# A change to a kernel

A Trainium2 kernel in raw Bass. Each change is traced through the code before it is run; then its result is given, and at the end why.

## The inputs

From the reference program:

~~~python
D_MODEL = 1024
BATCH = 1
SEQ = 256
DEPTH = 2
FOX_HEADS = 8
FOX_DIM = 64
DSA_HEADS = 8
DSA_DIM = 64
IDX_HEADS = 8
IDX_DIM = 32
DSA_MAX_TOPK = 256
RET_HEADS = 4
RET_QK_DIM = 64
RET_V_DIM = 128
RET_CHUNK = 128
Q_BLOCK = 128
FFN_HIDDEN = ((8 * D_MODEL + 3 * 256 - 1) // (3 * 256)) * 256
ROPE_THETA = 10000.0
NORM_EPS = 1e-6
FOX_W = FOX_HEADS * FOX_DIM
DSA_W = DSA_HEADS * DSA_DIM
RET_QK_W = RET_HEADS * RET_QK_DIM
RET_V_W = RET_HEADS * RET_V_DIM
N_BRANCH = 3
IN_SIZES = (FOX_W, FOX_W, FOX_W, FOX_HEADS,
            DSA_W, DSA_DIM, DSA_DIM, IDX_HEADS * IDX_DIM, IDX_DIM, IDX_HEADS,
            RET_QK_W, RET_QK_W, RET_V_W, RET_V_W,
            N_BRANCH * D_MODEL)
IN_COLS = sum(IN_SIZES)
kernel_name = 'hybrid_fox_dsa_retention_block'
_drawn_inputs = setup_inputs
def setup_inputs(seed: int = 0) -> dict:
    key = jax.random.key(seed)
    ks = jax.random.split(key, 17)
    def nrm(k, shape, scale):
        return jax.random.normal(k, shape, jnp.float32) * scale
    res_scale = (2.0 * DEPTH) ** -0.5
    return {
        'x': nrm(ks[0], (BATCH, SEQ, D_MODEL), 1.0),
        'ln1_g': 1.0 + nrm(ks[1], (DEPTH, D_MODEL), 0.05),
        'w_in': nrm(ks[2], (DEPTH, D_MODEL, IN_COLS), D_MODEL ** -0.5),
        'fox_b_f': 3.0 + nrm(ks[3], (DEPTH, FOX_HEADS), 0.5),
        'fox_q_norm': 1.0 + nrm(ks[4], (DEPTH, FOX_DIM), 0.05),
        'fox_k_norm': 1.0 + nrm(ks[5], (DEPTH, FOX_DIM), 0.05),
        'dsa_q_norm': 1.0 + nrm(ks[6], (DEPTH, DSA_DIM), 0.05),
        'dsa_k_norm': 1.0 + nrm(ks[7], (DEPTH, DSA_DIM), 0.05),
        'ret_out_norm': 1.0 + nrm(ks[8], (DEPTH, RET_HEADS, RET_V_DIM), 0.05),
        'w_fox_out': nrm(ks[9], (DEPTH, FOX_W, D_MODEL), FOX_W ** -0.5),
        'w_dsa_out': nrm(ks[10], (DEPTH, DSA_W, D_MODEL), DSA_W ** -0.5),
        'w_ret_out': nrm(ks[11], (DEPTH, RET_V_W, D_MODEL), RET_V_W ** -0.5),
        'w_o': nrm(ks[12], (DEPTH, D_MODEL, D_MODEL), D_MODEL ** -0.5 * res_scale),
        'ln2_g': 1.0 + nrm(ks[13], (DEPTH, D_MODEL), 0.05),
        'w_ffn_in': nrm(ks[14], (DEPTH, D_MODEL, 2 * FFN_HIDDEN), D_MODEL ** -0.5),
        'w_ffn_out': nrm(ks[15], (DEPTH, FFN_HIDDEN, D_MODEL), FFN_HIDDEN ** -0.5 * res_scale),
    }
def setup_inputs(seed=0):
    import zlib
    import numpy as np
    out = dict(_drawn_inputs(seed))
    spreads = {}
    factors = {'fox_q_norm': 8.0,
     'fox_k_norm': 8.0,
     'dsa_q_norm': 8.0,
     'dsa_k_norm': 8.0,
     'ret_out_norm': 4.727}
    for name, (base, spread) in spreads.items():
        noise = np.random.default_rng([zlib.crc32(name.encode()), seed]).standard_normal(out[name].shape)
        drawn = base * np.exp(spread * noise) if base else spread * noise
        out[name] = jnp.asarray(drawn.astype(out[name].dtype))
    for name, factor in factors.items():
        out[name] = (out[name] * factor).astype(out[name].dtype)
    return out
~~~

## The kernel

This version passes the check below. Parts that the changes do not touch are left out, as marked.

~~~python
import numpy as np
import concourse.bass as bass
from concourse import mybir
from contextlib import ExitStack
D, SEQ, DEPTH, P = 1024, 256, 2, 128
T = SEQ // P
H, HD, IH, ID, RH, RV = 8, 64, 8, 32, 4, 128
FF = 2816
TOPK = 64
EPS = 1e-6
FV, ZB, FF_, DQ, DV, IQ, IW = 1024, 1536, 1536, 1544, 2120, 2184, 2472
ZC, RQ, RVC, RG, ZG = 2480, 2480, 2992, 3504, 4016
IN_COLS = ZG + 3 * D
NEG, TAKEN, TAKEN_CUT = -1e30, -3e38, -2e38
COL = 512
RING = 4
FF_TILES = FF // 256
LEAD = 3
TILE_COLS = (1536, 2048, 0, 512, 1024, 2560, 3072, 3584) + tuple(range(ZG, IN_COLS, COL))
NARROW = 7
U_IN, U_BR, U_WO = 0, 56, 68
U_FI, U_FO, UNITS = 76, 120, 144
SLOT_UNITS = UNITS // RING
BRANCH_GATE = (1, 0, 2)
WO_UNITS = ((0, 0), (0, 1), (1, 0), (1, 1), (0, 2), (0, 3), (1, 2), (1, 3))
def rope_and_masks():
    f = np.float32
    pos = np.arange(SEQ, dtype=f)
    def rope(half):
        inv = (f(10000.0) ** (-np.arange(half, dtype=f) / f(half))).astype(f)
        ang = (pos[:, None] * inv[None]).astype(f).astype(np.float64)
        c, s = np.cos(ang).astype(f), np.sin(ang).astype(f)
        both = np.concatenate([c, c, -s, s], 1)
        return both.reshape(T, P, 2, 2 * half).transpose(1, 2, 0, 3).reshape(P, -1)
# ... lines 35 to 45 left out
RETQK_SCALE = 64 ** -0.5
C_ID, C_UPTO, C_ONES, C_MASK, C1_COLS = 0, 128, 256, 384, 640
R_COS64, R_SIN64, R_COS32, R_SIN32, R_DECAY = 0, 128, 256, 320, 384
C2_COLS = R_DECAY + RH * 3 * P
G_FQ, G_FK, G_DQ, G_DK, G_RET, G_B, G_COLS = 0, 64, 128, 192, 256, 768, 776
TQ_IDX, TQ_DSA, TQ_RET, TQ_COLS = 0, 384, 1024, 1536
T_BLOCKS = [(0, 1), (2,), (3, 4), (5, 6), (7,), (8, 9), (10, 11)]
B_IK, B_DQ, B_DK, B_RQ, B_RK = 2, 3, 7, 8, 10
S_N1, S_YT, S_MG, S_N2, S_HID, SPLITS = 0, 4, 10, 14, 18, 29
def tile_width(tile):
    return ZG - TILE_COLS[tile] if tile == NARROW else COL
def schedule():
    steps, units = [], iter(range(U_FI + 4))
    def unit(count=1):
        for _ in range(count):
            u = next(units)
            steps.append(("unit", u))
            if u % 4 == 0 and 4 <= u <= U_BR:
                steps.append(("evac", u // 4 - 1))
            if U_BR + 2 <= u <= U_WO and u % 2 == 0:
                steps.append(("branch", (u - U_BR) // 2 - 1))
    def add(*more):
        steps.extend(more)
    add(("n1", 0), ("n1", 1))
    unit()
    add(("n1", 2), ("n1", 3), ("rms", 0))
    unit(8)
    add(("forget", 0), ("irope", 0))
    unit()
    add(("dsums", 0), ("t", 0), ("t", 1))
    unit()
    add(("cum", 0), ("idx", 0), ("idx", 1))
    unit()
# ... lines 79 to 98 left out
    add(("fnorm", 0))
    unit(2)
    for r in range(4, 8):
        add(("pick", r))
        unit()
    add(("picked", 0), ("t", 5), ("t", 6), ("ds", 0))
    unit()
    def heads(kind, extra):
        for h in range(H):
            if kind == "f" and h % 2 and h < H - 1:
                add(("fT", h // 2 + 1))
            if h < H - 1:
                add((kind + "s", h + 1))
            add((kind + "p", h))
            add(*extra.get(h, ()))
            unit()
            add((kind + "o", h))
    heads("d", {4: [("heads_out", 0)]})
    add(("rs", 0), ("rs", 1))
    unit()
    add(("ro", 0), ("ro", 1), ("heads_out", 1), ("rs", 2), ("rs", 3))
    unit()
    add(("ro", 2), ("ro", 3), ("fT", 0), ("fs", 0))
    unit()
    add(("yt", 0), ("yt", 1))
    heads("f", {4: [("heads_out", 2)]})
# ... lines 125 to 158 left out
        elif name in ("idx", "ds", "fs", "rs"):
            order.append((name, n, n % 2))
        elif name in ("dp", "fp"):
            order.append((name, n, 2))
        elif name in ("do", "fo") and n % 4 == 0:
# ... lines 164 to 174 left out
SCHEDULE = schedule()
PLAN, BANK_USES = small_bank_plan(SCHEDULE)
def last_unit(tile):
    if tile < 14:
        return 4 * tile + 3
    if tile < 20:
        return U_BR + 2 * (tile - 14) + 1
    if tile < 22:
        return U_WO + (5, 7)[tile - 20]
    if tile < 33:
        return U_FI + 4 * (tile - 22) + 3
    return U_FO + 12 * (tile - 33) + 11
DVE_LINKS, POOL_LINKS = 50, 10
def build(nc, x, w_in, w_fox_out, w_dsa_out, w_ret_out, w_o, w_ffn_in, w_ffn_out,
# ... lines 189 to 191 left out
    ALU, ACT, AX = mybir.AluOpType, mybir.ActivationFunctionType, mybir.AxisListType
    ds = bass.ds
    with ExitStack() as ctx:
        def sb(name, shape, dt=f32):
            return ctx.enter_context(nc.sbuf_tensor(name, shape, dt))
        def sem(name):
            return ctx.enter_context(nc.semaphore(name))
        x_sb = sb("x_sb", [P, T, D])
# ... lines 200 to 205 left out
        con = sb("con", [P, C1_COLS])
        rope = sb("rope", [P, C2_COLS])
# ... lines 208 to 210 left out
        lncols = sb("lncols", [P, 2 * DEPTH * 8])
        lncol = sb("lncol", [P, 2, 8])
# ... lines 213 to 236 left out
        def at(name, shape, word, dt=f32):
            return nc.alloc_sbuf_tensor_at(name, shape, dt, offset=arena_at + 4 * word)
        z_a = at("z_a", [P, T, ZB], 0)
        fT = at("fT", [HD + 2, 2, 2, 2, SEQ], T * ZB)
# ... lines 241 to 245 left out
              for b, word in enumerate((tT_at, 0, T * ZB))]
        hT_hi = at("hT_hi", [P, FF // P, SEQ], 0, f32r)
        hT_lo = at("hT_lo", [P, FF // P, SEQ], FF // P * SEQ, f32r)
        pool_tmp = gates[:, :, 2 * D:2 * D + 2 * RH * HD].rearrange("p t (h d) -> p t h d", h=2 * RH)
        sig_rg = qa[:, :, :, :].rearrange("p t h d -> p (t h d)")[:, 0:T * COL].rearrange("p (t c) -> p t c", t=T)
        gated = qa[:, :, :, :].rearrange("p t h d -> p (t h d)")[:, T * COL:2 * T * COL].rearrange("p (t c) -> p t c", t=T)
        scr = nrm[:, :, :].rearrange("p t c -> p (t c)")
        acc = ctx.enter_context(nc.psum_tensor("acc", [P, 4, COL], f32))
        small = ctx.enter_context(nc.psum_tensor("small", [P, 4, COL], f32))
        consts_in = sem("consts_in")
        gain_in = sem("gain_in")
        resid = sem("resid")
        loaded = [sem(f"loaded{s}") for s in range(RING)]
        rounded = sem("rounded")
        split = sem("split")
        used = sem("used")
        z_ready = sem("z_ready")
        branch_taken = sem("branch_taken")
        small_full = [sem(f"small_full{b}") for b in range(4)]
        tr_hi, tr_split = sem("tr_hi"), sem("tr_split")
        x_squared, x_rstd = sem("x_squared"), sem("x_rstd")
        heads_squared, heads_ssq, heads_rstd = sem("heads_squared"), sem("heads_ssq"), sem("heads_rstd")
# ... lines 268 to 277 left out
        param_ready = sem("param_ready")
        dve_order, act_order, pool_order = sem("dve_order"), sem("act_order"), sem("pool_order")
        ln_tp, ln_cols = sem("ln_tp"), sem("ln_cols")
        stored = sem("stored")
        carried = sem("carried")
        def full_at(layer, name, j):
            bank, k = PLAN[name, j]
            return small_full[bank], layer * BANK_USES[bank] + k + 1
# ... lines 286 to 296 left out
        def bank_free(layer, name, j):
            b, k = PLAN[name, j]
            before = next(step for step, place in PLAN.items() if place == (b, k - 1))
            return released(layer, *before)
        def own_wait(eng):
            eng.sem_inc(carried, 1)
        def tile_done(layer, tile, more=0):
            return used, layer * UNITS + more + RING + last_unit(tile) + 1
        def bank(name, j):
            return small[:, PLAN[name, j][0], :]
        block = ctx.enter_context(nc.Block())
        @block.sync
        def _(sp):
            sp.dma_start(con[:], table1).then_inc(consts_in, 16)
            sp.dma_start(x_sb[:], x.rearrange("b (t p) d -> p (b t) d", p=P)).then_inc(resid, 16)
            for n, g in enumerate((ln1_g, ln2_g)):
                sp.dma_start(lnrows[n * 8 * DEPTH:(n + 1) * 8 * DEPTH, :],
                             g.rearrange("l (k p) -> (l k) p", p=P)).then_inc(consts_in, 16)
            sp.dma_start(rope[:], table2).then_inc(consts_in, 16)
            def unit(layer, u, slot, dst, src):
                sp.wait_ge(split, layer * UNITS + u + 1)
                if u == 8:
                    own_wait(sp)
                sp.dma_start(dst, src).then_inc(loaded[slot], 16)
            def rows(w, layer, r, col, cols, k=2):
                return w[ds(layer, 1), r * P:(r + k) * P, col:col + cols] \
                    .rearrange("a (k p) n -> p (a k) n", p=P)
            with sp.Fori(0, DEPTH) as layer:
                for tile in range(14):
                    for u in range(4):
                        cols = tile_width(tile)
                        unit(layer, 4 * tile + u, u, raw[:, u, :, 0:cols],
                             rows(w_in, layer, 2 * u, TILE_COLS[tile], cols))
                for b, w in enumerate((w_dsa_out, w_fox_out, w_ret_out)):
                    for ct in range(2):
                        for u in range(2):
                            n = U_BR + 4 * b + 2 * ct + u
                            unit(layer, n, n % RING, raw[:, n % RING], rows(w, layer, 2 * u, ct * COL, COL))
                for n, (ct, r) in enumerate(WO_UNITS):
                    unit(layer, U_WO + n, n % RING, raw[:, n % RING], rows(w_o, layer, 2 * r, ct * COL, COL))
                def ff_unit(n, u, s, more=0):
                    srcs = [w_ffn_in[ds(layer, 1), (2 * u + k) * P:(2 * u + k + 1) * P, :]
                            .rearrange("a p (g n) -> p (a g) n", g=2)[:, :, s] for k in range(2)]
                    sp.wait_ge(split, layer * UNITS + more + (U_FI + n * 4 + u + 1))
                    for k in range(2):
                        sp.dma_start(raw[:, u, k].rearrange("p (g n) -> p g n", g=2), srcs[k]) \
                            .then_inc(loaded[u], 16)
                for u in range(4):
                    ff_unit(0, u, slice(0, 256))
                with sp.Fori(0, 5) as i:
                    for n in (1, 2):
                        for u in range(4):
                            ff_unit(n, u, ds(i * 512 + n * 256, 256), i * 8)
                for ct in range(2):
                    for u in range(12):
                        k = 2 if u < 10 else 1
                        r = 2 * u if u < 11 else 21
                        n = U_FO + 12 * ct + u
                        unit(layer, n, n % RING, raw[:, n % RING, 0:k], rows(w_ffn_out, layer, r, ct * COL, COL, k))
            for t in range(T):
                sp.wait_ge(resid, 16 + 8 * DEPTH)
                sp.dma_start(out[0, t * P:(t + 1) * P, :], x_sb[:, t, :]).then_inc(stored, 16)
            sp.wait_ge(stored, 32)
        def loads_before(u):
            return u // RING + 1 + max(0, min(u, U_FO - 1) - U_FI + RING) // RING * (u >= U_FI)
        SLOT_LOADS = loads_before(UNITS - 1)
        assert SLOT_LOADS == SLOT_UNITS + FF_TILES
        @block.gpsimd
        def _(pool):
            links = [0]
            def link(ins, layer):
                links[0] += 1
                ins.then_inc(pool_order, 1)
                pool.wait_ge(pool_order, layer * POOL_LINKS + links[0] + 1)
            nc.gpsimd.memset(half[:], -0.5).then_inc(pool_order, 1)
            pool.wait_ge(pool_order, 1)
            pool.wait_ge(consts_in, 64)
            def rsqrt(layer, v, n, count, done, scaled=None):
                own_wait(pool)
                link(nc.gpsimd.tensor_scalar(v, v, 1.0 / count, EPS, ALU.mult, ALU.add), layer)
                op = nc.gpsimd.tensor_tensor(v, v, half[:, 0:n], ALU.pow)
                if scaled is not None:
                    link(op, layer)
                    own_wait(pool)
                    op = nc.gpsimd.tensor_scalar(scaled, scaled, HD ** -0.5, None, ALU.mult)
                op.then_inc(done, 1)
            with pool.Fori(0, DEPTH) as layer:
                pool.wait_ge(x_squared, 2 * layer + 1)
                rsqrt(layer, xssq[:], T, D, x_rstd)
                for n, (v, heads) in enumerate(((ssq_d, 9), (ssq_f, 2 * H))):
                    pool.wait_ge(heads_ssq, 2 * layer + n + 1)
                    rsqrt(layer, v[:].rearrange("p t h -> p (t h)"), T * heads, HD, heads_rstd, v[:, :, 0:H])
                pool.wait_ge(z_ready, layer * 14 + 7)
                rh = 2 * RH
                zr = z_c[:, :, RQ - ZC:RQ - ZC + rh * HD].rearrange("p t (h d) -> p t h d", h=rh)
                tr = tq[:, :, TQ_RET:TQ_COLS].rearrange("p t (h d) -> p t h d", h=rh)
                cos = rope[:, R_COS64:R_SIN64].rearrange("p (t d) -> p t d", t=T)
                sin = rope[:, R_SIN64:R_COS32].rearrange("p (t d) -> p t d", t=T)
                for t in range(T):
                    nc.gpsimd.tensor_tensor(tr[:, t], zr[:, t], cos[:, t].unsqueeze(1).broadcast_to([P, rh, HD]), ALU.mult)
                    for a in range(2):
                        b = 1 - a
                        last = nc.gpsimd.tensor_tensor(
                            pool_tmp[:, t, :, 32 * a:32 * a + 32], zr[:, t, :, 32 * b:32 * b + 32],
                            sin[:, t, 32 * a:32 * a + 32].unsqueeze(1).broadcast_to([P, rh, 32]), ALU.mult)
                    link(last, layer)
                    last = nc.gpsimd.tensor_tensor(tr[:, t], tr[:, t], pool_tmp[:, t], ALU.add)
                last.then_inc(ret_roped, 1)
                pool.wait_ge(sig_rg_ready, layer + 1)
                link(nc.gpsimd.tensor_tensor(sig_rg, sig_rg, z_c[:, :, RG - ZC:RG - ZC + COL], ALU.mult), layer)
                nc.gpsimd.tensor_tensor(sig_rg, sig_rg, gain[:, G_RET:G_RET + COL].unsqueeze(1)
                                        .broadcast_to([P, T, COL]), ALU.mult).then_inc(ret_gate, 1)
                pool.wait_ge(ret_out, 2 * layer + 2)
                rsqrt(layer, rssq[:].rearrange("p t h -> p (t h)"), T * RH, RV, ret_rstd)
                pool.wait_ge(x_squared, 2 * layer + 2)
                rsqrt(layer, xssq[:], T, D, x_rstd)
                assert links[0] == POOL_LINKS, links
        @block.scalar
        def _(act):
            act.sem_inc(z_ready, 1)
            act.wait_ge(ln_tp, 1)
            nc.scalar.activation(lncols[:], small[:, 0, 0:32], ACT.Copy).then_inc(ln_cols, 1)
            def round_unit(layer, u, slot, cols=COL, k=2, at=None):
                more, loads = at if at else (0, 0)
                act.wait_ge(loaded[slot], layer * (16 * SLOT_LOADS) + loads + 16 * loads_before(u))
                act.wait_ge(used, layer * UNITS + more + u + 1)
                nc.scalar.activation(w_hi[:, slot, 0:k, 0:cols], raw[:, slot, 0:k, 0:cols],
                                     ACT.Copy).then_inc(rounded, 1)
            def round_transposed(layer, name, j, step, dst, scale=None):
                act.wait_ge(*full_at(layer, name, j))
                src = bank(name, j).rearrange("p (k s) -> p k s", k=2)
                if scale is None:
                    nc.scalar.activation(dst, src, ACT.Copy).then_inc(tr_hi, 1)
                else:
                    for k in range(2):
                        last = nc.scalar.activation(dst[:, k], src[:, k], ACT.Copy, scale=scale[:, k:k + 1])
                    last.then_inc(tr_hi, 1)
            factor = [xssq[:, t:t + 1] for t in range(T)]
            with act.Fori(0, DEPTH) as layer:
                def evac(tile):
                    act.wait_ge(*tile_done(layer, tile))
                    if tile == 0:
                        act.wait_ge(x_rstd, 2 * layer + 1)
                    if tile == 12:
                        act.wait_ge(ret_roped, layer + 1)
                    src = [acc[:, 2 * (tile % 2) + t, 0:tile_width(tile)] for t in range(T)]
                    for t in range(T):
# ... lines 444 to 455 left out
                    last.then_inc(z_ready, 1)
                def attend(kind, h):
                    k = "df".index(kind)
                    act.wait_ge(s_ready, layer * 2 * H + k * H + h + 1)
                    for t in range(T):
                        c = slice(0, P) if t == 0 else slice(P, 3 * P)
                        last = nc.scalar.activation(prob[:, h % 2, c], prob[:, h % 2, c], ACT.Exp,
                                                    bias=nmax[:, k, h, t:t + 1], scale=-1.0,
                                                    accum_out=rsum[:, k, t, h:h + 1])
                    last.then_inc(p_ready, 1)
                for u in range(LEAD):
                    round_unit(layer, u, u)
                act.wait_ge(param_ready, layer + 1)
                for name, n in SCHEDULE:
                    if name == "unit":
                        u = n + LEAD
                        round_unit(layer, u, u % RING, tile_width(u // 4) if u < U_BR else COL)
                    elif name in ("n1", "n2"):
                        round_transposed(layer, name, n, 0, act_hi[:, 2 * n:2 * n + 2],
                                         lncol[:, int(name == "n2"), 2 * n:2 * n + 2])
                    elif name == "mg":
                        round_transposed(layer, "mg", n, 0, act_hi[:, 2 * n:2 * n + 2])
                    elif name == "yt":
                        round_transposed(layer, "yt", n, 0, yT[n // 2][0][:, 2 * (n % 2):2 * (n % 2) + 2])
                    elif name == "rms":
                        act.wait_ge(resid, layer * 8 + 16 + 4 * n)
                        for t in range(T):
                            last = nc.scalar.activation(nrm[:, t], x_sb[:, t], ACT.Square, accum_out=xssq[:, t:t + 1])
                        last.then_inc(x_squared, 1)
                        if n == 0:
                            for c, g in ((G_FQ, fox_q_norm), (G_FK, fox_k_norm), (G_DQ, dsa_q_norm), (G_DK, dsa_k_norm),
                                         (G_RET, ret_out_norm.rearrange("l h d -> l (h d)")), (G_B, fox_b_f)):
                                w = g.shape[-1]
                                act.dma_start(gain[:, c:c + w], g[ds(layer, 1), :].broadcast_to([P, w])).then_inc(gain_in, 16)
                    elif name == "evac":
                        evac(n)
                    elif name == "forget":
                        act.wait_ge(z_ready, layer * 14 + 3)
                        nc.scalar.activation(tq[:, :, TQ_DSA:TQ_DSA + 9 * HD], z_b[:, :, DQ - ZB:DQ - ZB + 9 * HD],
                                             ACT.Square).then_inc(heads_squared, 1)
                        nc.scalar.preload_act_table_set("natural_log_exp_and_others")
                        act.wait_ge(f_abs, layer + 1)
                        nc.scalar.activation(fbias[:, 2], fbias[:, 1], ACT.Exp).then_inc(act_order, 1)
                        act.wait_ge(act_order, layer + 1)
                        nc.scalar.activation(fbias[:, 3], fbias[:, 2], ACT.Ln, bias=1.0).then_inc(f_ln, 1)
                    elif name == "t":
                        act.wait_ge(*full_at(layer, "t", n))
                        b = T_BLOCKS[n]
                        nc.scalar.activation(tT[:, b[0]:b[-1] + 1], bank("t", n)[:, 0:len(b) * SEQ]
                                             .rearrange("p (b s) -> p b s", s=SEQ), ACT.Copy).then_inc(t_ready, 1)
                    elif name == "idx":
                        act.wait_ge(*full_at(layer, "idx", n))
                        if n >= 2:
                            act.wait_ge(scored, layer * 2 * IH + 2 * n - 2)
                        nc.scalar.activation(rel[:, n % 2], bank("idx", n)[:, 0:3 * P], ACT.Relu).then_inc(rel_ready, 1)
                    elif name == "fsquares":
                        act.wait_ge(z_ready, layer * 14 + 5)
                        for t in range(T):
                            last = nc.scalar.activation(qa[:, t, :, 0:HD], z_a[:, t, 0:2 * H * HD]
                                                        .rearrange("p (h d) -> p h d", d=HD), ACT.Square)
                        last.then_inc(heads_squared, 1)
                    elif name == "fT":
                        act.wait_ge(*full_at(layer, "fq", n))
                        nc.scalar.activation(fT[:, n % 2, 0], bank("fq", n)[0:HD + 2, :]
                                             .rearrange("p (h s) -> p h s", h=2), ACT.Copy).then_inc(fq_ready, 1)
                    elif name in ("ds", "fs"):
                        attend(name[0], n)
                    elif name in ("dp", "fp"):
                        act.wait_ge(*full_at(layer, name, n))
                        nc.scalar.activation(probT[:, n % 2], bank(name, n)[:, 0:3 * P], ACT.Copy).then_inc(pT_ready, 1)
                    elif name == "ro" and n % 2:
                        r = n // 2
                        act.wait_ge(*full_at(layer, "ro", r))
                        src = bank("ro", r).rearrange("p (t h d) -> p t h d", t=T, h=2)
                        nc.scalar.activation(y[:, :, D + r * 2 * RV:D + (r + 1) * 2 * RV],
                                             bank("ro", r).rearrange("p (t c) -> p t c", t=T), ACT.Copy).then_inc(ret_copied, 1)
                        act.wait_ge(ret_copied, 2 * layer + r + 1)
                        for t in range(T):
                            for h in range(2):
# ... lines 535 to 539 left out
                    elif name == "sigmoid":
                        act.wait_ge(z_ready, layer * 14 + n + 2)
                        g = gates[:, :, TILE_COLS[n] - ZG:TILE_COLS[n] - ZG + COL]
                        nc.scalar.activation(g, g, ACT.Sigmoid).then_inc(gates_ready, 1)
                nc.scalar.preload_act_table_set("silu_and_others")
                def silu(n, b, more=0):
                    act.wait_ge(*tile_done(layer, 22 + n, more))
                    for t in range(T):
                        last = nc.scalar.activation(hid[:, b, t], acc[:, 2 * b + t, 0:256], ACT.Silu, scale=factor[t])
                    last.then_inc(silu_ready, 1)
                def ff_tile(n, i=None):
                    j = 0 if i is None else i
                    silu(n - 1, (n - 1) % 2, j * 8)
                    for u in range(4 * n, 4 * n + 4):
                        round_unit(layer, U_FI + u + LEAD, (u + LEAD) % RING, at=None if i is None else (i * 8, i * 64))
                        if u % 4 == 2:
                            b, k = PLAN["hid", n - 1]
                            act.wait_ge(small_full[b], layer * BANK_USES[b] + j + k + 1)
                            kt = slice(2 * n - 2, 2 * n) if i is None else ds(i * 4 + 2 * (n - 1), 2)
                            nc.scalar.activation(hT_hi[:, kt], small[:, b].rearrange("p (k s) -> p k s", k=2),
                                                 ACT.Copy).then_inc(tr_hi, 1)
                act.wait_ge(x_rstd, 2 * layer + 2)
                with act.Fori(0, 4) as i:
                    ff_tile(1, i)
# ... lines 564 to 566 left out
                silu(10, 0)
                for u in range(LEAD, 24):
                    round_unit(layer, U_FO + u, u % RING, k=2 if u % 12 < 10 else 1)
                    if u == LEAD + 2:
                        round_transposed(layer, "hid", 10, 0, hT_hi[:, 20:22])
        @block.vector
        def _(dve):
            links = [0]
            dve.sem_inc(split, RING)
            dve.sem_inc(hid_ready, 1)
            dve.wait_ge(consts_in, 64)
            dve.wait_ge(ln_cols, 1)
            with dve.Fori(0, DEPTH) as layer:
                def link(ins):
                    links[0] += 1
                    ins.then_inc(dve_order, 1)
                    return links[0]
                def after(n):
                    dve.wait_ge(dve_order, layer * DVE_LINKS + n)
                def split_unit(u, slot, cols=COL, k=2, more=0):
                    dve.wait_ge(rounded, layer * UNITS + more + u + 1)
                    nc.vector.tensor_tensor(w_lo[:, slot, 0:k, 0:cols], raw[:, slot, 0:k, 0:cols],
                                            w_hi[:, slot, 0:k, 0:cols].bitcast(f32), ALU.subtract).then_inc(split, 1)
                def split_transposed(name, j, step, hi, lo, scale=None):
                    dve.wait_ge(tr_hi, layer * SPLITS + step + 1)
                    src = bank(name, j).rearrange("p (k s) -> p k s", k=2)
                    if scale is None:
                        last = nc.vector.tensor_tensor(lo, src, hi.bitcast(f32), ALU.subtract)
                    else:
                        for k in range(2):
                            last = nc.vector.scalar_tensor_tensor(lo[:, k], src[:, k], scale[:, k:k + 1],
                                                                  hi[:, k].bitcast(f32), ALU.mult, ALU.subtract)
                    last.then_inc(tr_split, 1)
                for n in range(2):
                    last = nc.vector.tensor_copy(lncol[:, n], lncols[:, ds(layer * 8 + n * 16, 8)])
                last.then_inc(param_ready, 1)
                dve.wait_ge(param_ready, layer + 1)
                for u in range(LEAD):
                    split_unit(u, u)
                def rope_heads(src, dst, heads, width, cos, sin):
                    hw = width // 2
                    tmp = scr[:, 0:T * heads * width].rearrange("p (t h d) -> p t h d", t=T, h=heads)
                    cos = cos.rearrange("p (t d) -> p t d", t=T)
                    sin = sin.rearrange("p (t d) -> p t d", t=T)
                    nc.vector.tensor_tensor(dst, src, cos.unsqueeze(2).broadcast_to([P, T, heads, width]), ALU.mult)
                    for a in range(2):
                        b = 1 - a
                        last = nc.vector.tensor_tensor(
                            tmp[:, :, :, hw * a:hw * a + hw], src[:, :, :, hw * b:hw * b + hw],
                            sin[:, :, hw * a:hw * a + hw].unsqueeze(2).broadcast_to([P, T, heads, hw]), ALU.mult)
                    after(link(last))
                    after(link(nc.vector.tensor_tensor(dst, dst, tmp, ALU.add)))
                def scores(kind, h):
                    k = "df".index(kind)
                    dve.wait_ge(*full_at(layer, kind + "s", h))
                    if h >= 2:
                        dve.wait_ge(*full_at(layer, kind + "p", h - 2))
                    elif k:
                        dve.wait_ge(*full_at(layer, "ro", 1))
# ... lines 626 to 632 left out
                    last.then_inc(s_ready, 1)
                def heads_out(kind, g):
                    k = "df".index(kind)
                    dve.wait_ge(p_ready, layer * 2 * H + k * H + 4 * g + 4)
                    after(link(nc.vector.reciprocal(rinv[:, k, :, 4 * g:4 * g + 4], rsum[:, k, :, 4 * g:4 * g + 4])))
                    dve.wait_ge(*full_at(layer, kind + "o", g))
                    o = bank(kind + "o", g).rearrange("p (t h d) -> p t h d", t=T, h=4)
                    col = (COL if kind == "d" else 0) + g * 256
                    nc.vector.tensor_tensor(y[:, :, col:col + 256].rearrange("p t (h d) -> p t h d", h=4), o,
                                            rinv[:, k, :, 4 * g:4 * g + 4].unsqueeze(3).broadcast_to([P, T, 4, HD]),
                                            ALU.mult).then_inc(y_ready, 1)
                def add_x(tile, ct):
                    dve.wait_ge(*tile_done(layer, tile))
                    for t in range(T):
                        cols = slice(ct * COL, (ct + 1) * COL)
                        nc.vector.tensor_tensor(x_sb[:, t, cols], x_sb[:, t, cols], acc[:, 2 * (tile % 2) + t],
                                                ALU.add).then_inc(resid, 1)
                zd = z_b[:, :, DQ - ZB:DQ - ZB + 9 * HD].rearrange("p t (h d) -> p t h d", d=HD)
                td = tq[:, :, TQ_DSA:TQ_RET].rearrange("p t (h d) -> p t h d", d=HD)
                zf = z_a[:, :, 0:2 * H * HD].rearrange("p t (h d) -> p t h d", d=HD)
                parts = [slice(0, P), slice(P, 3 * P)]
                found, picked = [0, 0], [0, 0]
                for name, n in SCHEDULE:
                    if name == "unit":
                        u = n + LEAD
                        split_unit(u, u % RING, tile_width(u // 4) if u < U_BR else COL)
                    elif name in ("n1", "n2"):
                        split_transposed(name, n, (S_N1 if name == "n1" else S_N2) + n, act_hi[:, 2 * n:2 * n + 2],
                                         act_lo[:, 2 * n:2 * n + 2], lncol[:, int(name == "n2"), 2 * n:2 * n + 2])
                    elif name == "mg":
                        split_transposed("mg", n, S_MG + n, act_hi[:, 2 * n:2 * n + 2], act_lo[:, 2 * n:2 * n + 2])
                    elif name == "yt":
                        hi, lo = (part[:, 2 * (n % 2):2 * (n % 2) + 2] for part in yT[n // 2])
                        split_transposed("yt", n, S_YT + n, hi, lo)
                    elif name == "forget":
                        dve.wait_ge(z_ready, layer * 14 + 3)
                        dve.wait_ge(gain_in, layer * 96 + 96)
                        nc.vector.tensor_scalar(iw[:], z_b[:, :, IW - ZB:], (ID * IH) ** -0.5, None, ALU.mult)
                        after(link(nc.vector.tensor_tensor(fbias[:, 0], z_b[:, :, 0:H], gain[:, G_B:G_B + H].unsqueeze(1)
                                                           .broadcast_to([P, T, H]), ALU.add)))
                        nc.vector.scalar_tensor_tensor(fbias[:, 1], fbias[:, 0], -1.0, fbias[:, 0],
                                                       ALU.mult, ALU.min).then_inc(f_abs, 1)
                    elif name == "irope":
                        zi = z_b[:, :, IQ - ZB:IQ - ZB + 9 * ID].rearrange("p t (h d) -> p t h d", d=ID)
                        ti = tq[:, :, 0:TQ_DSA].rearrange("p t (h d) -> p t h d", d=ID)
# ... lines 678 to 798 left out
                def gate_up(n, b, more=0):
                    dve.wait_ge(silu_ready, layer * FF_TILES + more + n + 1)
                    for t in range(T):
                        last = nc.vector.scalar_tensor_tensor(hid[:, b, t], acc[:, 2 * b + t, 256:512], xssq[:, t:t + 1],
                                                              hid[:, b, t], ALU.mult, ALU.mult)
                    last.then_inc(hid_ready, 1)
                def ff_tile(n, i=None):
                    j = 0 if i is None else i
                    gate_up(n - 1, (n - 1) % 2, j * 2)
                    for u in range(4 * n, 4 * n + 4):
                        split_unit(U_FI + u + LEAD, (u + LEAD) % RING, more=j * 8)
                        if u % 4 == 2:
                            b = PLAN["hid", n - 1][0]
                            dve.wait_ge(tr_hi, layer * SPLITS + j * 2 + S_HID + n)
                            kt = slice(2 * n - 2, 2 * n) if i is None else ds(i * 4 + 2 * (n - 1), 2)
                            nc.vector.tensor_tensor(hT_lo[:, kt], small[:, b].rearrange("p (k s) -> p k s", k=2),
                                                    hT_hi[:, kt].bitcast(f32), ALU.subtract).then_inc(tr_split, 1)
# ... lines 816 to 821 left out
                for u in range(LEAD, 24):
                    split_unit(U_FO + u, u % RING, k=2 if u % 12 < 10 else 1)
                    if u == LEAD + 2:
                        split_transposed("hid", 10, S_HID + 10, hT_hi[:, 20:22], hT_lo[:, 20:22])
                    if u == 12 + LEAD:
                        add_x(33, 0)
                add_x(34, 1)
                assert links[0] == DVE_LINKS, links
        @block.tensor
        def _(pe):
            pe.sem_inc(used, RING)
            ident = con[:, C_ID:C_ID + P]
            pe.wait_ge(consts_in, 64)
            pe.wait_ge(resid, 16)
            nc.tensor.transpose(small[:, 0, 0:32], lnrows[:], con[0:32, C_ID:C_ID + 32]).then_inc(ln_tp, 1)
            pe.wait_ge(ln_cols, 1)
            with pe.Fori(0, DEPTH) as layer:
                def multiply(u, tile, kt, hi, lo, first, last, cols=COL, k=2, more=0):
                    slot = u % RING
                    pe.wait_ge(split, layer * UNITS + more + RING + u + 1)
                    for kk in range(k):
                        for j, (a, w) in enumerate(((hi, w_hi), (lo, w_hi), (hi, w_lo))):
                            for t in range(T):
                                mm = nc.tensor.matmul(acc[:, 2 * (tile % 2) + t, 0:cols],
                                                      a[:, kt + kk, t * P:(t + 1) * P], w[:, slot, kk, 0:cols],
                                                      start=first and kk == 0 and j == 0,
                                                      stop=last and kk == k - 1 and j == 2)
                    mm.then_inc(used, 1)
                def transposed(name, j, src, free=True):
                    if free:
                        pe.wait_ge(*bank_free(layer, name, j))
                    for kk in range(2):
                        for t in range(T):
                            c = kk * SEQ + t * P
                            last = nc.tensor.transpose(bank(name, j)[:, c:c + P],
                                                       src[:, t, kk * P:(kk + 1) * P], ident)
                    last.then_inc(small_full[PLAN[name, j][0]], 1)
                def scores(name, j, q, k):
                    nc.tensor.matmul(bank(name, j)[:, 0:P], q[:, 0:P], k[:, 0:P], start=True, stop=True)
                    nc.tensor.matmul(bank(name, j)[:, P:3 * P], q[:, P:SEQ], k[:, 0:SEQ], start=True, stop=True) \
                        .then_inc(small_full[PLAN[name, j][0]], 1)
                def weighted(o, pT, v0, v1):
                    nc.tensor.matmul(o[0], pT[:, 0:P], v0, start=True, stop=True)
                    nc.tensor.matmul(o[1], pT[:, P:2 * P], v0, start=True, stop=False)
                    return nc.tensor.matmul(o[1], pT[:, 2 * P:3 * P], v1, start=False, stop=True)
                def unit(u):
                    if u < U_BR:
                        tile, r, n, hi, lo = u // 4, u % 4, 4, act_hi, act_lo
                        if r == 0 and tile >= 2:
                            pe.wait_ge(z_ready, layer * 14 + tile)
                        if tile == 0:
                            pe.wait_ge(tr_split, layer * SPLITS + S_N1 + r + 1)
                    elif u < U_WO:
                        j = (u - U_BR) // 2
                        tile, r, n, (hi, lo) = 14 + j, u % 2, 2, yT[j // 2]
                        if r == 0:
                            pe.wait_ge(*((z_ready, layer * 14 + 14 + j) if j < 2 else (branch_taken, layer * 6 + j - 1)))
                        pe.wait_ge(tr_split, layer * SPLITS + S_YT + 2 * (j // 2) + r + 1)
                    elif u < U_FI:
                        ct, r = WO_UNITS[u - U_WO]
                        tile, n, hi, lo = 20 + ct, 4, act_hi, act_lo
                        if r == 0:
                            pe.wait_ge(branch_taken, layer * 6 + 5 + ct)
                        pe.wait_ge(tr_split, layer * SPLITS + S_MG + r + 1)
                    else:
                        tile, r, n, hi, lo = 22, u - U_FI, 4, act_hi, act_lo
                        if r == 0:
                            pe.wait_ge(resid, layer * 8 + 16 + 2)
                        pe.wait_ge(tr_split, layer * SPLITS + S_N2 + r + 1)
                    multiply(u, tile, 2 * r, hi, lo, r == 0, r == n - 1, tile_width(tile) if u < U_BR else COL)
                for name, n in SCHEDULE:
                    if name == "unit":
                        unit(n)
                    elif name in ("n1", "n2"):
                        pe.wait_ge(resid, layer * 8 + 14 + (4 if name == "n2" else 0) + 2 * (n // 2))
                        transposed(name, n, x_sb[:, :, 2 * P * n:2 * P * (n + 1)], free=name == "n2")
                    elif name == "mg":
                        pe.wait_ge(merged, layer * 2 + n // 2 + 1)
                        transposed("mg", n, nrm[:, :, 2 * P * n:2 * P * (n + 1)])
                    elif name == "yt":
                        pe.wait_ge(y_ready, layer * 5 + (1, 2, 3, 4, 5, 5)[n])
                        c = (COL, 0, D)[n // 2] + 2 * P * (n % 2)
                        transposed("yt", n, y[:, :, c:c + 2 * P])
                    elif name == "t":
# ... lines 906 to 992 left out
                def hidden_T(n, more=0):
                    b = PLAN["hid", n][0]
                    pe.wait_ge(hid_ready, layer * FF_TILES + more + n + 2)
                    pe.wait_ge(tr_split, layer * SPLITS + more + S_HID + n - 1)
                    for kk in range(2):
                        for t in range(T):
                            c = kk * SEQ + t * P
                            last = nc.tensor.transpose(small[:, b, c:c + P], hid[:, n % 2, t, kk * P:(kk + 1) * P], ident)
                    last.then_inc(small_full[b], 1)
                def ff_tile(n, i=0):
                    pe.wait_ge(hid_ready, layer * FF_TILES + i * 2 + n)
                    for u in range(4):
                        if u == 2:
                            hidden_T(n - 1, i * 2)
                        multiply(U_FI + 4 * n + u, 22 + n, 2 * u, act_hi, act_lo, u == 0, u == 3, more=i * 8)
                pe.wait_ge(resid, layer * 8 + 16 + 4)
                own_wait(pe)
                with pe.Fori(0, 4) as i:
                    ff_tile(1, i)
                    ff_tile(2, i)
                ff_tile(9)
                ff_tile(10)
                for ct in range(2):
                    pe.wait_ge(hid_ready, layer * FF_TILES + 11 + ct)
                    for u in range(12):
                        if ct == 0:
# ... lines 1019 to 1023 left out
_INS = ("x", "w_in", "w_fox_out", "w_dsa_out", "w_ret_out", "w_o", "w_ffn_in", "w_ffn_out", "ln1_g", "ln2_g",
        "fox_b_f", "fox_q_norm", "fox_k_norm", "dsa_q_norm", "dsa_k_norm", "ret_out_norm")
def kernel(**inputs):
    import concourse.bacc as bacc
    from concourse.bass_utils import run_bass_kernel_spmd
    nc = bacc.Bacc("TRN2", target_bir_lowering=False, num_devices=1)
    arrays = {f"{n}_dram": np.ascontiguousarray(inputs[n]) for n in _INS}
    for n, table in enumerate(rope_and_masks()):
        arrays[f"table{n + 1}_dram"] = table
    aps = [nc.dram_tensor(n, a.shape, mybir.dt.float32, kind="ExternalInput").ap() for n, a in arrays.items()]
    out = nc.dram_tensor("out_dram", (1, SEQ, D), mybir.dt.float32, kind="ExternalOutput").ap()
    build(nc, *aps, out)
    return run_bass_kernel_spmd(nc, [arrays], core_ids=[0]).results[0]["out_dram"]
~~~

## The check

Each version is built for the chip and then run in the instruction-level simulator with its race detector on. The run must end, and the outputs must be finite and agree with the reference within bounds. A version can fail by a data race, a semaphore race, a deadlock, NaN or inf, wrong values, a read of memory that it has not written, or a refusal by the build. The simulator fills memory that was never written with NaN and refuses most reads of bytes that still belong to an earlier tile.

## Change 1, to the kernel above

~~~diff
--- before.py
+++ after.py
@@ -66,7 +66,7 @@
                 steps.append(("branch", (u - U_BR) // 2 - 1))
     def add(*more):
         steps.extend(more)
-    add(("n1", 0), ("n1", 1))
+    add(("n1", 0), ("lead", 0), ("n1", 1), ("lead", 1), ("lead", 2))
     unit()
     add(("n1", 2), ("n1", 3), ("rms", 0))
     unit(8)
@@ -105,13 +105,13 @@
     unit()
     def heads(kind, extra):
         for h in range(H):
-            if kind == "f" and h % 2 and h < H - 1:
-                add(("fT", h // 2 + 1))
+            add((kind + "p", h))
             if h < H - 1:
                 add((kind + "s", h + 1))
-            add((kind + "p", h))
             add(*extra.get(h, ()))
             unit()
+            if kind == "f" and h % 2 == 0 and h < H - 2:
+                add(("fT", h // 2 + 1))
             add((kind + "o", h))
     heads("d", {4: [("heads_out", 0)]})
     add(("rs", 0), ("rs", 1))
@@ -252,6 +252,8 @@
         scr = nrm[:, :, :].rearrange("p t c -> p (t c)")
         acc = ctx.enter_context(nc.psum_tensor("acc", [P, 4, COL], f32))
         small = ctx.enter_context(nc.psum_tensor("small", [P, 4, COL], f32))
+        first_in = sem("first_in")
+        x_in = sem("x_in")
         consts_in = sem("consts_in")
         gain_in = sem("gain_in")
         resid = sem("resid")
@@ -307,12 +309,13 @@
         block = ctx.enter_context(nc.Block())
         @block.sync
         def _(sp):
-            sp.dma_start(con[:], table1).then_inc(consts_in, 16)
-            sp.dma_start(x_sb[:], x.rearrange("b (t p) d -> p (b t) d", p=P)).then_inc(resid, 16)
+            sp.dma_start(con[:, C_ID:C_ID + P], table1[:, C_ID:C_ID + P]).then_inc(first_in, 16)
             for n, g in enumerate((ln1_g, ln2_g)):
                 sp.dma_start(lnrows[n * 8 * DEPTH:(n + 1) * 8 * DEPTH, :],
-                             g.rearrange("l (k p) -> (l k) p", p=P)).then_inc(consts_in, 16)
-            sp.dma_start(rope[:], table2).then_inc(consts_in, 16)
+                             g.rearrange("l (k p) -> (l k) p", p=P)).then_inc(first_in, 16)
+            for n in range(4):
+                c = slice(2 * P * n, 2 * P * (n + 1))
+                sp.dma_start(x_sb[:, :, c], x[0, :, c].rearrange("(t p) d -> p t d", p=P)).then_inc(x_in, 16)
             def unit(layer, u, slot, dst, src):
                 sp.wait_ge(split, layer * UNITS + u + 1)
                 if u == 8:
@@ -353,10 +356,12 @@
                         r = 2 * u if u < 11 else 21
                         n = U_FO + 12 * ct + u
                         unit(layer, n, n % RING, raw[:, n % RING, 0:k], rows(w_ffn_out, layer, r, ct * COL, COL, k))
-            for t in range(T):
-                sp.wait_ge(resid, 16 + 8 * DEPTH)
-                sp.dma_start(out[0, t * P:(t + 1) * P, :], x_sb[:, t, :]).then_inc(stored, 16)
-            sp.wait_ge(stored, 32)
+            for ct in range(2):
+                for t in range(T):
+                    sp.wait_ge(resid, 8 + 8 * DEPTH - 3 + 2 * ct + t)
+                    c = slice(ct * COL, (ct + 1) * COL)
+                    sp.dma_start(out[0, t * P:(t + 1) * P, c], x_sb[:, t, c]).then_inc(stored, 16)
+            sp.wait_ge(stored, 64)
         def loads_before(u):
             return u // RING + 1 + max(0, min(u, U_FO - 1) - U_FI + RING) // RING * (u >= U_FI)
         SLOT_LOADS = loads_before(UNITS - 1)
@@ -370,7 +375,7 @@
                 pool.wait_ge(pool_order, layer * POOL_LINKS + links[0] + 1)
             nc.gpsimd.memset(half[:], -0.5).then_inc(pool_order, 1)
             pool.wait_ge(pool_order, 1)
-            pool.wait_ge(consts_in, 64)
+            pool.wait_ge(consts_in, 32)
             def rsqrt(layer, v, n, count, done, scaled=None):
                 own_wait(pool)
                 link(nc.gpsimd.tensor_scalar(v, v, 1.0 / count, EPS, ALU.mult, ALU.add), layer)
@@ -414,6 +419,8 @@
         @block.scalar
         def _(act):
             act.sem_inc(z_ready, 1)
+            for table, dst, c in ((table1, con, slice(C_UPTO, C1_COLS)), (table2, rope, slice(0, C2_COLS))):
+                act.dma_start(dst[:, c], table[:, c]).then_inc(consts_in, 16)
             act.wait_ge(ln_tp, 1)
             nc.scalar.activation(lncols[:], small[:, 0, 0:32], ACT.Copy).then_inc(ln_cols, 1)
             def round_unit(layer, u, slot, cols=COL, k=2, at=None):
@@ -463,11 +470,14 @@
                                                     bias=nmax[:, k, h, t:t + 1], scale=-1.0,
                                                     accum_out=rsum[:, k, t, h:h + 1])
                     last.then_inc(p_ready, 1)
-                for u in range(LEAD):
-                    round_unit(layer, u, u)
+                for n in range(2):
+                    last = nc.scalar.activation(lncol[:, n], lncols[:, ds(layer * 8 + n * 16, 8)], ACT.Copy)
+                last.then_inc(param_ready, 1)
                 act.wait_ge(param_ready, layer + 1)
                 for name, n in SCHEDULE:
-                    if name == "unit":
+                    if name == "lead":
+                        round_unit(layer, n, n)
+                    elif name == "unit":
                         u = n + LEAD
                         round_unit(layer, u, u % RING, tile_width(u // 4) if u < U_BR else COL)
                     elif name in ("n1", "n2"):
@@ -478,7 +488,8 @@
                     elif name == "yt":
                         round_transposed(layer, "yt", n, 0, yT[n // 2][0][:, 2 * (n % 2):2 * (n % 2) + 2])
                     elif name == "rms":
-                        act.wait_ge(resid, layer * 8 + 16 + 4 * n)
+                        act.wait_ge(x_in, 64)
+                        act.wait_ge(resid, layer * 8 + 8 + 4 * n)
                         for t in range(T):
                             last = nc.scalar.activation(nrm[:, t], x_sb[:, t], ACT.Square, accum_out=xssq[:, t:t + 1])
                         last.then_inc(x_squared, 1)
@@ -574,8 +585,7 @@
             links = [0]
             dve.sem_inc(split, RING)
             dve.sem_inc(hid_ready, 1)
-            dve.wait_ge(consts_in, 64)
-            dve.wait_ge(ln_cols, 1)
+            dve.sem_inc(resid, 8)
             with dve.Fori(0, DEPTH) as layer:
                 def link(ins):
                     links[0] += 1
@@ -597,12 +607,6 @@
                             last = nc.vector.scalar_tensor_tensor(lo[:, k], src[:, k], scale[:, k:k + 1],
                                                                   hi[:, k].bitcast(f32), ALU.mult, ALU.subtract)
                     last.then_inc(tr_split, 1)
-                for n in range(2):
-                    last = nc.vector.tensor_copy(lncol[:, n], lncols[:, ds(layer * 8 + n * 16, 8)])
-                last.then_inc(param_ready, 1)
-                dve.wait_ge(param_ready, layer + 1)
-                for u in range(LEAD):
-                    split_unit(u, u)
                 def rope_heads(src, dst, heads, width, cos, sin):
                     hw = width // 2
                     tmp = scr[:, 0:T * heads * width].rearrange("p (t h d) -> p t h d", t=T, h=heads)
@@ -653,7 +657,9 @@
                 parts = [slice(0, P), slice(P, 3 * P)]
                 found, picked = [0, 0], [0, 0]
                 for name, n in SCHEDULE:
-                    if name == "unit":
+                    if name == "lead":
+                        split_unit(n, n)
+                    elif name == "unit":
                         u = n + LEAD
                         split_unit(u, u % RING, tile_width(u // 4) if u < U_BR else COL)
                     elif name in ("n1", "n2"):
@@ -665,6 +671,7 @@
                         hi, lo = (part[:, 2 * (n % 2):2 * (n % 2) + 2] for part in yT[n // 2])
                         split_transposed("yt", n, S_YT + n, hi, lo)
                     elif name == "forget":
+                        dve.wait_ge(consts_in, 32)
                         dve.wait_ge(z_ready, layer * 14 + 3)
                         dve.wait_ge(gain_in, layer * 96 + 96)
                         nc.vector.tensor_scalar(iw[:], z_b[:, :, IW - ZB:], (ID * IH) ** -0.5, None, ALU.mult)
@@ -831,8 +838,7 @@
         def _(pe):
             pe.sem_inc(used, RING)
             ident = con[:, C_ID:C_ID + P]
-            pe.wait_ge(consts_in, 64)
-            pe.wait_ge(resid, 16)
+            pe.wait_ge(first_in, 48)
             nc.tensor.transpose(small[:, 0, 0:32], lnrows[:], con[0:32, C_ID:C_ID + 32]).then_inc(ln_tp, 1)
             pe.wait_ge(ln_cols, 1)
             with pe.Fori(0, DEPTH) as layer:
@@ -886,14 +892,16 @@
                     else:
                         tile, r, n, hi, lo = 22, u - U_FI, 4, act_hi, act_lo
                         if r == 0:
-                            pe.wait_ge(resid, layer * 8 + 16 + 2)
+                            pe.wait_ge(resid, layer * 8 + 8 + 2)
                         pe.wait_ge(tr_split, layer * SPLITS + S_N2 + r + 1)
                     multiply(u, tile, 2 * r, hi, lo, r == 0, r == n - 1, tile_width(tile) if u < U_BR else COL)
                 for name, n in SCHEDULE:
                     if name == "unit":
                         unit(n)
                     elif name in ("n1", "n2"):
-                        pe.wait_ge(resid, layer * 8 + 14 + (4 if name == "n2" else 0) + 2 * (n // 2))
+                        if name == "n1":
+                            pe.wait_ge(x_in, 16 * (n + 1))
+                        pe.wait_ge(resid, layer * 8 + 6 + (4 if name == "n2" else 0) + 2 * (n // 2))
                         transposed(name, n, x_sb[:, :, 2 * P * n:2 * P * (n + 1)], free=name == "n2")
                     elif name == "mg":
                         pe.wait_ge(merged, layer * 2 + n // 2 + 1)
@@ -1005,7 +1013,7 @@
                         if u == 2:
                             hidden_T(n - 1, i * 2)
                         multiply(U_FI + 4 * n + u, 22 + n, 2 * u, act_hi, act_lo, u == 0, u == 3, more=i * 8)
-                pe.wait_ge(resid, layer * 8 + 16 + 4)
+                pe.wait_ge(resid, layer * 8 + 8 + 4)
                 own_wait(pe)
                 with pe.Fori(0, 4) as i:
                     ff_tile(1, i)
~~~

### Trace

1. Hunks in order.
 - `schedule()`: `("lead", 0..2)` entries are placed among `n1`. In `heads`, `p` goes before the next `s`, and `fT` moves after `unit`.
 - Semaphores `first_in` and `x_in` are added.
 - SP: the identity and gain rows go to `first_in`. `x_sb` arrives as four column quarters on `x_in`. The output goes as four DMAs on `stored`.
 - Pool: `consts_in` target becomes 32.
 - ACT: two table DMAs on `consts_in`, `lncol` copies moved here, lead rounding moved into the schedule, `rms` waits changed.
 - DVE: starting waits, `lncol` copies and lead splits removed. `resid` is seeded with 8. `forget` waits for constants.
 - PE: `first_in` 48, `x_in` 16*(n+1), and `resid` offsets lowered by 8.

2. `resid` arithmetic. The DMA's 16 became `dve.sem_inc(resid, 8)`, and each `add_x` still adds 2, so a layer adds 8.
 - Layer 0 `n1`: targets 6, 6, 8, 8, met by the seed. Layer 1: 14, 14, 16, 16. Before tile 33 of layer 0 the value is 12, then 14 after `add_x(33, 0)` and 16 after `add_x(34, 1)`.
 - `n2`: 10 and 12 in layer 0, 18 and 20 in layer 1, after tiles 20 and 21.
 - `rms`: 8 and 12, then 16 and 20. These agree with whole-row needs.
 - Output: `8 + 16 - 3 + 2*ct + t` gives 21, 22, 23, 24, exactly the last four adds, in the order DVE issues them. VectorE is strict FIFO by the Trainium skill's tensor engine page. `stored` is awaited only at 64, the total of four DMAs. The count closes.

3. Lead units. Initially `used` = 4 and `split` = 4.
 - ACT `round_unit(layer, 0..2)` needs `used` 1, 2, 3 and the first loads. DVE then raises `split` to 5, 6, 7. PE `multiply(0)` needs 5.
 - SP loads units 0 to 3 against `split` 1 to 4, then unit 4 against 5.
 - ACT and DVE both take `n1 0`, lead 0, `n1 1`, lead 1, lead 2, and then unit 0 prepares unit 3, so both see units in numeric order.
 - PE's printed chain has no `lead` branch, and DVE-only names such as `irope` already pass through it.

4. Head reordering.
 - For kind `f`, `fT 1` follows unit at h = 0, while `fs 2` comes at h = 1. `fT 2` follows h = 2 before `fs 4` at h = 3. `fT 3` follows h = 4 before `fs 6` at h = 5.
 - `fT` slot n % 2: `fT 2` overwrites pair 0, whose last score `fs 1` was placed at h = 0. `fT 3` overwrites pair 1, last used by `fs 3` at h = 2.
 - `dp h` needs attention h, issued an iteration earlier. Bank releases come from left-out lines, so nothing is concluded about them.

5. Constants.
 - Identity columns are under `first_in` 48, the full total of three DMAs. The rest of `con` and `rope` are two ACT DMAs, awaited at the full 32 by Pool and by DVE at `forget`.
 - ACT's `Ln` waits for `f_abs`, which DVE produces after that wait. PE's later reads of upper-triangle constants are in left-out lines, so their chain cannot be shown whole. Nothing printed reads them sooner.

6. `lncol` as destination. DVE reads `scale[:, k:k+1]` from `lncol` after `tr_hi`, which ACT raises only after `act.wait_ge(param_ready, layer + 1)`. The layer 1 overwrite comes after ACT's waits on FFN tiles, whose PE work waited for every `n2` split. The new writer is ordered with its readers.

7. `lncols` as source. Who orders its bytes before the new read? ACT's queue now holds:
 - `nc.scalar.activation(lncols[:], small[:, 0, 0:32], ACT.Copy).then_inc(ln_cols, 1)`
 - loop entry of `act.Fori(0, DEPTH)`
 - `nc.scalar.activation(lncol[:, n], lncols[:, ds(layer * 8 + n * 16, 8)], ACT.Copy)` for n = 0 and 1.

 At layer 0 the reads cover columns 0–7 and 16–23, both written by the activation directly before. The old reader was DVE, behind `dve.wait_ge(ln_cols, 1)`, and that wait was removed with the move. The only printed remaining wait on `ln_cols` is PE's. ACT's `param_ready` wait comes after the reads.

8. Can ACT's own order close step 7? The vector engine page of the Trainium skill reports that the pipeline flush does not make a same-engine read-after-write safe, gives a stale ScalarE accumulator result used by the next op as a case, and says a semaphore is needed. The kernel acts accordingly: `Exp` into `fbias[:, 2]` raises `act_order`, ACT waits on it, and only then does `Ln` read. The `ro` copy likewise raises `ret_copied` and ACT waits before reading `y`. A per-engine loop entry shows no wait for the activation's completion. The pair on `lncols` therefore stays unordered, in the first trip. In layer 1 later waits have long covered the write.

9. `x_in`. Four DMAs go out back to back with no wait between them, all incrementing `x_in`, and PE waits 16, 32, 48, 64. Can 16 be reached without quarter 0 landed? The Trainium skill's DMA page says a shared semaphore can fill from a later DMA's engines before the earlier one is complete. Each quarter has 128 partitions, hence 16 independent engines: 15 increments of quarter 0 plus one of quarter 1 satisfy 16. So the waits at 16, 32 and 48 do not prove their quarters; only 64 does. This is a second fault, possible by arrival order, and could be reported as a semaphore race.

10. Order of the two. PE reaches its first `x_in` wait only after `ln_cols`, which the `lncols` activation raises on completion. ACT's unguarded read is next on its queue behind that same activation and needs no semaphore, so it is met no later than PE's wait. It is also missing on every schedule. The rest of the counts hold. The forecast is a data race between ACT's write of `lncols` and its read into `lncol`, with the shared `x_in` as the rival fault.

Verdict before the run: it fails with a data race (chance of passing: 7 in 100).

### Result

The version failed with a data race.

~~~text
RaceCondition: Single-core race (core 0)
READ(lncols) without proper synchronization with prior op WRITE(lncols) which is Activation instruction #3, but this READ is only synchronized with Activation instructions through #0.
Prior Instruction I-1130 : ACT Activation wait:S[ln_tp]>=1 out=[dt.float32@lncols_set:[[32, 128], [1, 32]]] in=[dt.float32@small_set:[[2048, 128], [1, 32]], 0, 1, 0] func=ActivationFunctionType.Copy  update:S[ln_cols]++1
Current Instruction I-1142 : ACT Activation out=[dt.float32@lncol_set:[[16, 128], [1, 8]]] in=[dt.float32@lncols_set:R[Activation_tmp_1140][[32, 128], [1, 8]], 0, 1, 0] func=ActivationFunctionType.Copy 
~~~

## Trying a fix

Steps 7 and 8 found it: I-1130, Activation #3, writes `lncols`, and I-1142 reads it while synchronized only through #0. ACT must wait on `ln_cols`. Step 9's shared `x_in` is mended too: with the four DMAs going out back to back with no wait between them, each quarter needs its own semaphore for its early wait to hold.

~~~diff
--- before.py
+++ after.py
@@ -254,5 +254,5 @@
         small = ctx.enter_context(nc.psum_tensor("small", [P, 4, COL], f32))
         first_in = sem("first_in")
-        x_in = sem("x_in")
+        x_in = [sem(f"x_in{n}") for n in range(4)]
         consts_in = sem("consts_in")
         gain_in = sem("gain_in")
@@ -316,5 +316,5 @@
             for n in range(4):
                 c = slice(2 * P * n, 2 * P * (n + 1))
-                sp.dma_start(x_sb[:, :, c], x[0, :, c].rearrange("(t p) d -> p t d", p=P)).then_inc(x_in, 16)
+                sp.dma_start(x_sb[:, :, c], x[0, :, c].rearrange("(t p) d -> p t d", p=P)).then_inc(x_in[n], 16)
             def unit(layer, u, slot, dst, src):
                 sp.wait_ge(split, layer * UNITS + u + 1)
@@ -424,4 +424,5 @@
             act.wait_ge(ln_tp, 1)
             nc.scalar.activation(lncols[:], small[:, 0, 0:32], ACT.Copy).then_inc(ln_cols, 1)
+            act.wait_ge(ln_cols, 1)
             def round_unit(layer, u, slot, cols=COL, k=2, at=None):
                 more, loads = at if at else (0, 0)
@@ -489,5 +490,6 @@
                         round_transposed(layer, "yt", n, 0, yT[n // 2][0][:, 2 * (n % 2):2 * (n % 2) + 2])
                     elif name == "rms":
-                        act.wait_ge(x_in, 64)
+                        for quarter in x_in:
+                            act.wait_ge(quarter, 16)
                         act.wait_ge(resid, layer * 8 + 8 + 4 * n)
                         for t in range(T):
@@ -901,5 +903,5 @@
                     elif name in ("n1", "n2"):
                         if name == "n1":
-                            pe.wait_ge(x_in, 16 * (n + 1))
+                            pe.wait_ge(x_in[n], 16)
                         pe.wait_ge(resid, layer * 8 + 6 + (4 if name == "n2" else 0) + 2 * (n // 2))
                         transposed(name, n, x_sb[:, :, 2 * P * n:2 * P * (n + 1)], free=name == "n2")
~~~

ACT's wait for `ln_cols` at 1 covers both gain-column reads and is met by the earlier activation, so no cycle arises. Each `x_in` semaphore receives one DMA and is awaited at its full 16; `rms` waits for all four. Three semaphores are added. The `resid` totals are unchanged and close. The remaining risk is a fault hidden so far in the reordered heads, whose bank releases and constant reads rest partly on left-out lines. Chance of passing: 82 in 100.

The patched version passed the check.

The run confirms that the patched version passes, with the order of ACT's `lncols` read supplied by a wait on its writer; it was not run on a chip. The patch cures the fault, and early PE starts per quarter are kept, at the price of three more semaphores. The `x_in` hunks were not run alone, so the run does not prove that they were needed for the check.

## Why change 1 failed

The rule that decides the case comes from the message and from the vector engine page that step 8 names: issue order on one engine does not make a read-after-write safe. Before change 1 the reader stood on DVE behind `dve.wait_ge(ln_cols, 1)`, which waited for the writer's completion.

That page measures stale reads between adjacent VectorE operations and for a ScalarE accumulator output. The pair here is a plain ScalarE output and a read after a loop entry. It was not run on a chip, so harm there is possible but unsettled.

The trace in hindsight. Step 7 decided the case by finding that the moved read lost its `ln_cols` wait, and step 8 by finding that ACT's own order does not supply one.

Step 8 shortens one thing: "says a semaphore is needed". The page reports that AWS's compiler treats a same-engine read-after-write as needing a semaphore; for the measured stale reads it lists three removers: the semaphore, one intervening VectorE operation, or forced strict ordering.

Step 8 also says that ACT waits on `ret_copied` "before reading `y`". The wait is printed, but the lines after it are left out, and the printed `src` is the PSUM bank, so a read of `y` there is not shown. The `act_order` wait between `Exp` and `Ln` carries that point alone.

The counts recompute: `resid` 21 to 24, `first_in` 48, `stored` 64.

The second fault, step 9's shared `x_in`, is not in the patched version, which gives each quarter its own semaphore awaited at 16. Whether the checker would have reported it is not run.

Steps 4 and 5 left bank releases and PE's constant reads to left-out lines. Step 3's remark on PE's `lead` handling also rests partly on left-out lines.

To carry over. When a read moves onto the engine that wrote the data, check that some wait still orders it after the writer's completion, because ScalarE or VectorE queue order alone does not cover a read-after-write.
